# Evacuating the second tile's transposed residual and reordering the Vector engine's second layer-norm and router work for that tile

A Trainium2 kernel in raw Bass, reviewed for correctness before it was run.

## The reference

~~~python
import math
import jax, jax.numpy as jnp
from jax import lax
import numpy as np
D_MODEL = 1024
BATCH = 1
SEQ = 256
DEPTH = 1
HEAD_DIM = 64
N_HEADS_MIX = D_MODEL // HEAD_DIM
N_FOX = N_HEADS_MIX // 2
N_MOBA = N_HEADS_MIX - N_FOX
FOX_W = N_FOX * HEAD_DIM
MOBA_W = N_MOBA * HEAD_DIM
IN_COLS = 3 * FOX_W + N_FOX + 3 * MOBA_W
FOX_Q_BLOCK = 128
MOBA_BLOCK = 256
MOBA_TOPK = 3
MOBA_Q_CHUNK = 16
N_BUCKETS = 32
MAX_DISTANCE = 128
N_MEM = 256
N_CROSS_HEADS = 4
CROSS_HEAD_DIM = D_MODEL // N_CROSS_HEADS
N_EXPERTS = 32
TOP_K = 4
D_EXPERT = D_MODEL
SWIGLU_LIMIT = 7.0
SWIGLU_ALPHA = 1.702
EXPERT_BLOCK = 128
DEEPNORM_ALPHA = (2 * DEPTH) ** 0.25
DEEPNORM_BETA = (8 * DEPTH) ** -0.25
LN_EPS = 1e-5
kernel_name = "fox_moba_hymba_deepnorm_moe"
def layer_norm(x, g, b):
    x32 = x.astype(jnp.float32)
    mu = jnp.mean(x32, axis=-1, keepdims=True)
    var = jnp.mean(jnp.square(x32 - mu), axis=-1, keepdims=True)
    y = (x32 - mu) * lax.rsqrt(var + LN_EPS)
    return (y * g.astype(jnp.float32) + b.astype(jnp.float32)).astype(x.dtype)
def split_heads(t, n_heads, head_dim):
    B, S, _ = t.shape
    return t.reshape(B, S, n_heads, head_dim).transpose(0, 2, 1, 3)
def merge_heads(t):
    B, H, S, d = t.shape
    return t.transpose(0, 2, 1, 3).reshape(B, S, H * d)
def t5_bucket(dist):
    max_exact = N_BUCKETS // 2
    n = jnp.maximum(dist, 0)
    nf = jnp.maximum(n, 1).astype(jnp.float32)
    large = max_exact + (jnp.log(nf / max_exact) / math.log(MAX_DISTANCE / max_exact)
                         * (N_BUCKETS - max_exact)).astype(jnp.int32)
    large = jnp.minimum(large, N_BUCKETS - 1)
    return jnp.where(n < max_exact, n, large)
def fox_attention(q, k, v, log_f):
    B, H, S, d = q.shape
    c = jnp.cumsum(log_f, axis=-1)
    scale = d ** -0.5
    kpos = jnp.arange(S)
    def block(i):
        start = i * FOX_Q_BLOCK
        qb = lax.dynamic_slice_in_dim(q, start, FOX_Q_BLOCK, axis=2)
        cb = lax.dynamic_slice_in_dim(c, start, FOX_Q_BLOCK, axis=2)
        qpos = start + jnp.arange(FOX_Q_BLOCK)
        logits = jnp.einsum('bhqd,bhkd->bhqk', qb, k,
                            preferred_element_type=jnp.float32) * scale
        logits = logits + cb[..., :, None] - c[..., None, :]
        logits = jnp.where(kpos[None, :] <= qpos[:, None], logits, -jnp.inf)
        p = jax.nn.softmax(logits, axis=-1)
        return jnp.einsum('bhqk,bhkd->bhqd', p.astype(v.dtype), v)
    out = lax.map(block, jnp.arange(S // FOX_Q_BLOCK))
    return jnp.moveaxis(out, 0, 2).reshape(B, H, S, d)
def moba_attention(q, k, v, rel_bias):
    B, H, S, d = q.shape
    nblk = -(-S // MOBA_BLOCK)
    pad = nblk * MOBA_BLOCK - S
    kp = jnp.pad(k, ((0, 0), (0, 0), (0, pad), (0, 0)))
    vp = jnp.pad(v, ((0, 0), (0, 0), (0, pad), (0, 0)))
    kb = kp.reshape(B, H, nblk, MOBA_BLOCK, d)
    vb = vp.reshape(B, H, nblk, MOBA_BLOCK, d)
    kmean = jnp.mean(kb.astype(jnp.float32), axis=3)
    n_sel = min(MOBA_TOPK, nblk)
    scale = d ** -0.5
    bias_tab = rel_bias.T.astype(jnp.float32)
    bidx = jnp.arange(B)[:, None, None, None]
    hidx = jnp.arange(H)[None, :, None, None]
    hidx5 = jnp.arange(H)[None, :, None, None, None]
    offs = jnp.arange(MOBA_BLOCK)
    def chunk(ci):
        start = ci * MOBA_Q_CHUNK
        qc = lax.dynamic_slice_in_dim(q, start, MOBA_Q_CHUNK, axis=2)
        qpos = start + jnp.arange(MOBA_Q_CHUNK)
        own = start // MOBA_BLOCK
        gate = jnp.einsum('bhcd,bhnd->bhcn', qc.astype(jnp.float32), kmean)
        gate = jnp.where(jnp.arange(nblk) < own, gate, -jnp.inf)
        gval, sel = lax.top_k(gate, n_sel)
        sel_ok = gval > -jnp.inf
        ks = kb[bidx, hidx, sel]
        vs = vb[bidx, hidx, sel]
        lg_sel = jnp.einsum('bhcd,bhcnkd->bhcnk', qc, ks,
                            preferred_element_type=jnp.float32) * scale
        dist_sel = qpos[None, None, :, None, None] - (sel[..., None] * MOBA_BLOCK + offs)
        lg_sel = lg_sel + bias_tab[hidx5, t5_bucket(dist_sel)]
        lg_sel = jnp.where(sel_ok[..., None], lg_sel, -jnp.inf)
        k_own = lax.dynamic_slice_in_dim(kp, own * MOBA_BLOCK, MOBA_BLOCK, axis=2)
        v_own = lax.dynamic_slice_in_dim(vp, own * MOBA_BLOCK, MOBA_BLOCK, axis=2)
        lg_own = jnp.einsum('bhcd,bhkd->bhck', qc, k_own,
                            preferred_element_type=jnp.float32) * scale
        dist_own = qpos[:, None] - (own * MOBA_BLOCK + offs)[None, :]
        lg_own = lg_own + bias_tab[:, t5_bucket(dist_own)][None]
        lg_own = jnp.where(dist_own >= 0, lg_own, -jnp.inf)
        logits = jnp.concatenate(
            [lg_sel.reshape(B, H, MOBA_Q_CHUNK, n_sel * MOBA_BLOCK), lg_own], axis=-1)
        p = jax.nn.softmax(logits, axis=-1).astype(v.dtype)
        p_sel = p[..., :n_sel * MOBA_BLOCK].reshape(B, H, MOBA_Q_CHUNK, n_sel, MOBA_BLOCK)
        p_own = p[..., n_sel * MOBA_BLOCK:]
        return (jnp.einsum('bhcnk,bhcnkd->bhcd', p_sel, vs)
                + jnp.einsum('bhck,bhkd->bhcd', p_own, v_own))
    out = lax.map(chunk, jnp.arange(S // MOBA_Q_CHUNK))
    return jnp.moveaxis(out, 0, 2).reshape(B, H, S, d)
def hybrid_mixer(x, w_in, b_forget, w_out, rel_bias):
    proj = jnp.einsum('bsd,de->bse', x, w_in)
    cuts = [FOX_W, 2 * FOX_W, 3 * FOX_W, 3 * FOX_W + N_FOX,
            3 * FOX_W + N_FOX + MOBA_W, 3 * FOX_W + N_FOX + 2 * MOBA_W]
    q_f, k_f, v_f, f_logit, q_m, k_m, v_m = jnp.split(proj, cuts, axis=-1)
    log_f = jax.nn.log_sigmoid((f_logit + b_forget).astype(jnp.float32))
    log_f = log_f.transpose(0, 2, 1)
    o_f = fox_attention(split_heads(q_f, N_FOX, HEAD_DIM), split_heads(k_f, N_FOX, HEAD_DIM),
                        split_heads(v_f, N_FOX, HEAD_DIM), log_f)
    o_m = moba_attention(split_heads(q_m, N_MOBA, HEAD_DIM), split_heads(k_m, N_MOBA, HEAD_DIM),
                         split_heads(v_m, N_MOBA, HEAD_DIM), rel_bias)
    o = merge_heads(jnp.concatenate([o_f, o_m.astype(o_f.dtype)], axis=1))
    return jnp.einsum('bse,ed->bsd', o, w_out)
def memory_cross_attention(x, mem, w_q, w_k, w_v, w_o):
    q = split_heads(jnp.einsum('bsd,de->bse', x, w_q), N_CROSS_HEADS, CROSS_HEAD_DIM)
    k = split_heads(jnp.einsum('bmd,de->bme', mem, w_k), N_CROSS_HEADS, CROSS_HEAD_DIM)
    v = split_heads(jnp.einsum('bmd,de->bme', mem, w_v), N_CROSS_HEADS, CROSS_HEAD_DIM)
    logits = jnp.einsum('bhsd,bhmd->bhsm', q, k,
                        preferred_element_type=jnp.float32) * CROSS_HEAD_DIM ** -0.5
    p = jax.nn.softmax(logits, axis=-1).astype(v.dtype)
    o = merge_heads(jnp.einsum('bhsm,bhmd->bhsd', p, v))
    return jnp.einsum('bse,ed->bsd', o, w_o)
def moe_ffn(x, w_router, b_router, w_gate_up, b_gate_up, w_down, b_down):
    B, S, D = x.shape
    T = B * S
    TK = T * TOP_K
    xt = x.reshape(T, D)
    logits = (xt @ w_router + b_router).astype(jnp.float32)
    top_val, top_idx = lax.top_k(logits, TOP_K)
    gates = jax.nn.softmax(top_val, axis=-1)
    e_flat = top_idx.reshape(-1)
    order = jnp.argsort(e_flat)
    e_sorted = e_flat[order]
    counts = jnp.zeros((N_EXPERTS,), jnp.int32).at[e_flat].add(1)
    padded = ((counts + EXPERT_BLOCK - 1) // EXPERT_BLOCK) * EXPERT_BLOCK
    start = jnp.cumsum(counts) - counts
    pend = jnp.cumsum(padded)
    pstart = pend - padded
    rank = jnp.arange(TK, dtype=jnp.int32) - start[e_sorted]
    dest = jnp.zeros((TK,), jnp.int32).at[order].set(pstart[e_sorted] + rank)
    n_blocks = -(-TK // EXPERT_BLOCK) + N_EXPERTS
    n_pad = n_blocks * EXPERT_BLOCK
    slot_token = jnp.full((n_pad,), T, jnp.int32).at[dest].set(
        jnp.arange(TK, dtype=jnp.int32) // TOP_K)
    x_pad = jnp.concatenate([xt, jnp.zeros((1, D), xt.dtype)], axis=0)
    xs = x_pad[slot_token].reshape(n_blocks, EXPERT_BLOCK, D)
    block_expert = jnp.minimum(
        jnp.searchsorted(pend, jnp.arange(n_blocks, dtype=jnp.int32) * EXPERT_BLOCK, side='right'),
        N_EXPERTS - 1)
    def expert_block(args):
        xb, e = args
        h = xb @ w_gate_up[e] + b_gate_up[e]
        g, u = h[:, :D_EXPERT], h[:, D_EXPERT:]
        g = jnp.minimum(g, SWIGLU_LIMIT)
        u = jnp.clip(u, -SWIGLU_LIMIT, SWIGLU_LIMIT)
        glu = g * jax.nn.sigmoid(g * SWIGLU_ALPHA)
        return ((u + 1.0) * glu) @ w_down[e] + b_down[e]
    ys = lax.map(expert_block, (xs, block_expert)).reshape(n_pad, D)
    y = jnp.einsum('tkd,tk->td', ys[dest].reshape(T, TOP_K, D), gates.astype(ys.dtype))
    return y.reshape(B, S, D)
def setup_inputs(seed: int = 0) -> dict:
    key = jax.random.key(seed)
    ks = jax.random.split(key, 24)
    D, L, F, E = D_MODEL, DEPTH, D_EXPERT, N_EXPERTS
    beta = DEEPNORM_BETA
    def nrm(k, shape, scale):
        return jax.random.normal(k, shape, jnp.float32) * scale
    col_scale = jnp.concatenate([
        jnp.ones((2 * FOX_W,), jnp.float32), jnp.full((FOX_W,), beta, jnp.float32),
        jnp.ones((N_FOX + 2 * MOBA_W,), jnp.float32), jnp.full((MOBA_W,), beta, jnp.float32)])
    return {
        "x": nrm(ks[0], (BATCH, SEQ, D), 1.0),
        "mem": nrm(ks[1], (BATCH, N_MEM, D), 1.0),
        "w_in": nrm(ks[2], (L, D, IN_COLS), D ** -0.5) * col_scale,
        "b_forget": 3.0 + nrm(ks[3], (L, N_FOX), 1.0),
        "w_mix_out": nrm(ks[4], (L, D, D), beta * D ** -0.5),
        "rel_bias": nrm(ks[5], (N_BUCKETS, N_MOBA), 0.5),
        "ln1_g": 1.0 + nrm(ks[6], (L, D), 0.02),
        "ln1_b": nrm(ks[7], (L, D), 0.02),
        "w_cq": nrm(ks[8], (L, D, D), D ** -0.5),
        "w_ck": nrm(ks[9], (L, D, D), D ** -0.5),
        "w_cv": nrm(ks[10], (L, D, D), beta * D ** -0.5),
        "w_co": nrm(ks[11], (L, D, D), beta * D ** -0.5),
        "ln2_g": 1.0 + nrm(ks[12], (L, D), 0.02),
        "ln2_b": nrm(ks[13], (L, D), 0.02),
        "w_router": nrm(ks[14], (L, D, E), D ** -0.5),
        "b_router": nrm(ks[15], (L, E), 0.01),
        "w_gate_up": nrm(ks[16], (L, E, D, 2 * F), beta * D ** -0.5),
        "b_gate_up": nrm(ks[17], (L, E, 2 * F), 0.01),
        "w_down": nrm(ks[18], (L, E, F, D), beta * F ** -0.5),
        "b_down": nrm(ks[19], (L, E, D), 0.01),
        "ln3_g": 1.0 + nrm(ks[20], (L, D), 0.02),
        "ln3_b": nrm(ks[21], (L, D), 0.02),
    }
def reference(x, mem, w_in, b_forget, w_mix_out, rel_bias, ln1_g, ln1_b,
              w_cq, w_ck, w_cv, w_co, ln2_g, ln2_b,
              w_router, b_router, w_gate_up, b_gate_up, w_down, b_down,
              ln3_g, ln3_b):
    for l in range(DEPTH):
        h = hybrid_mixer(x, w_in[l], b_forget[l], w_mix_out[l], rel_bias)
        x = layer_norm(DEEPNORM_ALPHA * x + h, ln1_g[l], ln1_b[l])
        h = memory_cross_attention(x, mem, w_cq[l], w_ck[l], w_cv[l], w_co[l])
        x = layer_norm(DEEPNORM_ALPHA * x + h, ln2_g[l], ln2_b[l])
        h = moe_ffn(x, w_router[l], b_router[l], w_gate_up[l], b_gate_up[l],
                    w_down[l], b_down[l])
        x = layer_norm(DEEPNORM_ALPHA * x + h, ln3_g[l], ln3_b[l])
    return x
_drawn_inputs = setup_inputs
def setup_inputs(seed=0):
    import zlib
    import numpy as np
    out = dict(_drawn_inputs(seed))
    spreads = {}
    factors = {'rel_bias': 2.713,
     'b_router': 20.811,
     'b_gate_up': 26.391,
     'b_down': 8.0,
     'ln3_g': 8.725,
     'ln3_b': 8.12}
    for name, (base, spread) in spreads.items():
        noise = np.random.default_rng([zlib.crc32(name.encode()), seed]).standard_normal(out[name].shape)
        drawn = base * np.exp(spread * noise) if base else spread * noise
        out[name] = __import__('jax').numpy.asarray(drawn.astype(out[name].dtype))
    for name, factor in factors.items():
        out[name] = (out[name] * factor).astype(out[name].dtype)
    return out
~~~

## The kernel before

This version failed with a data race:

~~~text
PsumBankConflict: PSUM bank conflict (core 0): DVE READ(bank6) and the earlier Activation READ(bank6) both use PSUM bank 6, partitions 0-31, and nothing orders them: the earlier instruction is Activation instruction #123 and engine DVE is only synchronized with Activation instructions through #122. Two engines may not access one 2048-byte PSUM bank within the same 32-partition quadrant at the same time, reads included and whether or not their bytes overlap (here partitions 0-127 on Activation and 0-127 on DVE): the bank is one single-ported RAM per partition and the hardware does not arbitrate. On trn2 the NEFF runs to completion and NRT reports TRAINIUM_NC_ERROR_TYPE_PSUM_COLLISION (NRT_EXEC_COMPLETED_WITH_ERR, code 1004), a colliding read can return corrupted data and a colliding Activation or DVE write is mostly dropped; measured for every pairing of a PE write, an Activation read or write and a DVE read or write in one block, clean across quadrants and across banks. Order the two with a semaphore wait, or put them on different banks. (neuron-cc's scheduler fences such pairs, in a pass concourse does not run; Tile serializes the accesses to each PSUM bank.)
Prior Instruction I-656 : ACT Activation wait:S[filled6]>=14 out=[dt.float32@L_set+768:[[2048, 128], [1, 256]]] in=[dt.float32@bank6_set+256:[[512, 128], [1, 256]], 0, 1, 0] func=ActivationFunctionType.Copy  update:S[rT_act]++1
[cut]
~~~

Parts that the change does not touch are left out, as marked.

~~~python
import math
from contextlib import ExitStack
import numpy as np
import concourse.bass as bass
from concourse import mybir
P = 128
D = 1024
T = 256
TT = T // P
KD = D // P
HD = 64
NFOX = 8
NMOBA = 8
NH = NFOX + NMOBA
NPAIR = NH // 2
FW = NFOX * HD
NMEM = 256
NCH = 4
CHD = D // NCH
NE = 32
F = D
TOPK = 4
LIMIT = 7.0
SW_ALPHA = 1.702
ALPHA = 2.0 ** 0.25
EPS = 1e-5
NEG = -1e30
HALF = 512
CAP = 64
NBUCKETS, MAXDIST = 32, 128
XB = T // CAP - 1
NQ = NE * XB
MAXX = (T * TOPK) // CAP
NSTEP = NE + MAXX + 2
C_ID = 0
C_AID = C_ID + P
C_TRI = C_AID + P
C_ONE = C_TRI + P
C_STR = C_ONE + P
C_SEL = C_STR + P
C_MASK = C_SEL + P
# ... lines 42 to 44 left out
C_EID = C_IO32 + NE
C_BLK = C_EID + 1
C_EPS = C_BLK + 1
C_STK = C_EPS + 1
C_HM = C_STK + NE
NCONST = C_HM + P
BASE_PAIR = 6
GROUPS = ["qf", "kf", "vf", "qm", "km", "vm", "ck0", "ck1", "cv0", "wo0",
          "wo1", "cv1", "cq0", "cq1", "co0", "co1"]
GSLOTS = 6
CH = 6
GUC = 4
GUJ = KD // GUC
DNJ = KD // (CH - GUC)
SLOT = GUJ * 2 * F
ORDER = [4, 0, 1, 5, 6, 7, 8, 2, 3]
NSLOT = len(ORDER)
OPEN = 2 * NSLOT // CH
OPENING = ([(i, c) for i in range(2) for c in range(GUC)] + [(i, c) for i in range(2) for c in range(GUC, CH)]
           + [(e, c) for e in range(2, OPEN * 2) for c in range(CH)])
RINGED = OPEN * 2 * CH // NSLOT - OPEN * 2
FINAL = {(0, 0): 0, (0, 1): 1, (0, 2): 2, (0, 3): 3, (1, 0): 6, (1, 1): 7, (1, 2): 8, (1, 3): 4,
         (0, 4): 5, (0, 5): 0, (1, 4): 1, (1, 5): 2}
PIECES = [(4, 0, 2), (4, 2, 4), (5, 0, 2), (5, 2, 3), (5, 3, 4)]
# ... lines 69 to 100 left out
MIXER = [("a", 0), ("p", "qm", 0), ("a", 1), ("p", "km", 0), ("a", 2), ("p", "qm", 1), ("a", 3), ("p", "km", 1),
# ... lines 102 to 104 left out
CROSS = [("p", "cq0", 0), ("p", "cq0", 1), ("a", 0), ("p", "cq1", 0), ("a", 1), ("p", "cq1", 1), ("a", 2),
         ("a", 3), ("p", "cv1", 1), ("a", 4), ("a", 5)]
LAST_JOBS = [(4, ("co0", 0)), (5, ("co1", 0)), (6, ("co0", 1)), (7, ("rT", 0, 0)), (0, ("rT", 0, 1)),
             (1, ("rpart", 0)), (2, ("router", 0)), (3, ("rank", 0)),
             (4, ("co1", 1)), (5, ("rT", 1, 0)), (6, ("rT", 1, 1)), (7, ("rpart", 1)),
             (4, ("router", 1)), (5, ("rank", 1))]
def prefix_jobs():
# ... lines 112 to 141 left out
def hybrid_layer(nc, x, mem, w_in, b_forget, w_mix_out, rel_bias, ln1_g, ln1_b, w_cq, w_ck, w_cv, w_co,
# ... lines 143 to 145 left out
    ALU = mybir.AluOpType
    ACT = mybir.ActivationFunctionType
    AX = mybir.AxisListType.X
    JOB, USES = prefix_jobs()
    ctx = ExitStack()
    with ctx:
        ctx.enter_context(nc.allow_non_contiguous_dma("rows of weights, skewed and broadcast rows"))
        def sb(name, shape, dt=f32):
            return ctx.enter_context(nc.sbuf_tensor(name, shape, dt))
        def sem(name):
            return ctx.enter_context(nc.semaphore(name))
        ring = sb("ring", [P, CH, SLOT])
        K = sb("K", [P, NCONST])
# ... lines 159 to 168 left out
        L = sb("L", [P, 4, 512])
        PT = sb("PT", [P, 2, 512])
# ... lines 171 to 196 left out
        M = sb("M", [P, TT, NE])
# ... lines 198 to 200 left out
        E = sb("E", [P, TT, NE])
        gsum = sb("gsum", [P, TT, 2])
        RK = sb("RK", [P, TT, NSTEP])
        GT = sb("GT", [P, TT, NSTEP])
        SEL = sb("SEL", [P, NSTEP])
# ... lines 206 to 215 left out
        S = after[:, 1024:1280].rearrange("p (t c) -> p t c", t=TT)
# ... lines 217 to 240 left out
        ysb = flat_v[:, 512:1536].rearrange("p (i n) -> p i n", i=2)
        rT = after[:, 0:1024].rearrange("p (k t) -> p k t", k=KD)
        gbuf = reg_k[:, 1024:1536]
        ubuf = reg_k[:, 1536:2048]
        sig = reg_v[:, 0, 0:512]
        x1 = reg_v
        ident = K[:, C_ID:C_ID + P]
        bank = [ctx.enter_context(nc.psum_tensor(f"bank{b}", [P, HALF], f32)) for b in range(8)]
        gate_ps, up_ps, xy_ps, tr_ps = bank[0], bank[1], bank[2], bank[3]
        acc = [[bank[4], bank[5]], [bank[6], bank[7]]]
        t5_dram = nc.dram_tensor("t5_rows", (NMOBA, 3 * P), f32).ap()
        c_dram = nc.dram_tensor("c_rows", (NFOX, T), f32).ap()
        filled = [sem(f"filled{b}") for b in range(8)]
        evacuated = [sem(f"evacuated{b}") for b in range(8)]
        ident_in = sem("ident_in")
        const_in = sem("const_in")
        x_in = [sem(f"x{tt}_in") for tt in range(TT)]
        mem_in = sem("mem_in")
        wf_zeroed, wf_in = sem("wf_zeroed"), sem("wf_in")
        first_in = [sem(f"first{n}_in") for n in range(2)]
        rel_in = sem("rel_in")
        rel_one = sem("rel_one")
        lncol_in = sem("lncol_in")
        ln_in = [sem(f"ln{i}_in") for i in range(3)]
        router_in = sem("router_in")
        bgu_in = sem("bgu_in")
        bdn_in = sem("bdn_in")
        t5_stored = sem("t5_stored")
        t5_in = sem("t5_in")
        group_in = [sem(f"group_in{s}") for s in range(GSLOTS)]
        zeroed = sem("zeroed")
        dve_step = sem("dve_step")
        act_step = sem("act_step")
        fz_ready = sem("fz_ready")
        fl_ready = sem("fl_ready")
        logits_max = sem("logits_max")
        exp_done = sem("exp_done")
        rsum_ready = sem("rsum_ready")
        probs_ready = sem("probs_ready")
        c8_ready = sem("c8_ready")
        c_stored, c_in, decay_ready = sem("c_stored"), sem("c_in"), sem("decay_ready")
        rT_act = sem("rT_act")
        xhat_act, nmr1_ready = sem("xhat_act"), sem("nmr1_ready")
        var_ready = sem("var_ready")
        std_ready = sem("std_ready")
        xhat_ready = sem("xhat_ready")
        gained = sem("gained")
        ln_out = sem("ln_out")
        gw_ready, gsum_ready = sem("gw_ready"), sem("gsum_ready")
        nmr_ready, xn_ready, gained2 = sem("nmr_ready"), sem("xn_ready"), sem("gained2")
        gained2_dve = sem("gained2_dve")
        x2_pool, x2_dve = sem("x2_pool"), sem("x2_dve")
        s_tile0_ready = sem("s_tile0_ready")
        ntop_ready = sem("ntop_ready")
        gexp_ready = sem("gexp_ready")
        mask_ready = sem("mask_ready")
        rep_ready = sem("rep_ready")
        cand_ready = sem("cand_ready")
        pq_ready = sem("pq_ready")
        tab_done, tab_sb, pos_done, over_done = sem("tab_done"), sem("tab_sb"), sem("pos_done"), sem("over_done")
        tables_ready = sem("tables_ready")
        moe_zeroed = sem("moe_zeroed")
        slot_in = [sem(f"slot_in{n}") for n in range(NSLOT)]
        lent_in, ahead_in, ahead2_in, opened = sem("lent_in"), sem("ahead_in"), sem("ahead2_in"), sem("opened")
        piece_in = [sem(f"piece_in{j}") for j in range(len(PIECES))]
        chunks_used = sem("chunks_used")
        s_ready = sem("s_ready")
        sg_ready = sem("sg_ready")
        bsel_ready = sem("bsel_ready")
        xgTa_done, xgTb_done = sem("xgTa_done"), sem("xgTb_done")
        xgTa_sb, xgTb_sb = sem("xgTa_sb"), sem("xgTb_sb")
        gu_done, gu_read = sem("gu_done"), sem("gu_read")
        g_ready, sig_ready, gs_ready, h_ready = sem("g_ready"), sem("sig_ready"), sem("gs_ready"), sem("h_ready")
        hT_done, hT_sb = sem("hT_done"), sem("hT_sb")
        y_done, y_sb = sem("y_done"), sem("y_sb")
        sgT_done, sgT_sb = sem("sgT_done"), sem("sgT_sb")
        tile_done, further_done = sem("tile_done"), sem("further_done")
        nmr3_ready, xhat3_ready = sem("nmr3_ready"), sem("xhat3_ready")
        gained3, gained3_pool = sem("gained3"), sem("gained3_pool")
        biased, biased_pool = sem("biased"), sem("biased_pool")
        stored = sem("stored")
        def wait_bank(eng, name):
            b, n = JOB[name]
# ... lines 324 to 343 left out
        FOX_BASE = {"qf": 0, "kf": FW, "vf": 2 * FW}
        MOBA_BASE = 3 * FW + NFOX
        MOBA = {"qm": MOBA_BASE, "km": MOBA_BASE + FW, "vm": MOBA_BASE + 2 * FW}
# ... lines 347 to 533 left out
        def _(act):
# ... lines 535 to 539 left out
            def load_ln(i, g, b):
                act.dma_start(lng[i], g.to_broadcast([P, D])).then_inc(ln_in[i], 16)
                act.dma_start(lnb[i], b.to_broadcast([P, D])).then_inc(ln_in[i], 16)
            def copy(name, dst, src=None, scale=1.0):
                wait_filled(act, name)
                evac(nc.scalar.activation(dst, B(name)[:, :] if src is None else src, ACT.Copy, scale=scale), name)
            def two(name):
                return B(name)[:, :].rearrange("p (a t) -> p a t", a=2)
            act.dma_start(x_nat[:, 1, :], x[0, P:2 * P, :]).then_inc(x_in[1], 16)
            for j in (0, 2):
                copy(("xT", j), reg_b[:, 2 * j:2 * j + 2, :], B(("xT", j))[:, :].rearrange("p (a t) -> p a t", a=2))
            copy(("qf", 0), qT[:, 0:2, :], two(("qf", 0)), HD ** -0.5)
            copy(("qf", 1), qT[:, 2:4, :], two(("qf", 1)), HD ** -0.5)
            copy(("t5", 0), t5row, B(("t5", 0))[0:NMOBA, 0:3 * P])
            wait_evacuated(act, ("t5", 0))
            act.dma_start(t5_dram, t5row).then_inc(t5_stored, 16)
# ... lines 556 to 562 left out
            for j in (0, 2):
                copy(("mT", j), reg_c[:, 2 * j:2 * j + 2, :], B(("mT", j))[:, :].rearrange("p (a t) -> p a t", a=2))
            act.wait_ge(t5_stored, 16)
            wait_filled(act, ("mT", 3))
            act.dma_start(t5t, bass.AP(t5_dram.tensor, t5_dram.offset, [[1, P], [3 * P, NMOBA], [1, 2 * P]])).then_inc(t5_in, 16)
            copy(("vf", 0), reg_v[:, 0, 0:HALF])
            def evac_projection(g, j):
                if g == "qm":
                    copy((g, j), qT[:, 4 + 2 * j:6 + 2 * j, :], two((g, j)), HD ** -0.5)
                elif (g, j) == ("vm", 0):
                    copy((g, j), reg_v[:, 0, HALF:D])
                elif g[:2] == "cv":
                    c = int(g[2]) * HALF
                    copy((g, j), vc[:, j, c:c + HALF])
                elif g[:2] == "cq" and j == 0:
                    i = 4 * int(g[2])
                    copy((g, j), qcT[:, i:i + 2, :], B((g, j))[:, :].rearrange("p (a t) -> p a t", a=2), CHD ** -0.5)
            def exps(h, wid, src=None):
                act.wait_ge(logits_max, h + 1)
# ... lines 582 to 586 left out
            for what, *n in MIXER:
# ... lines 588 to 594 left out
                if 0 <= s - 1 < NPAIR:
                    for h in (2 * (s - 1), 2 * (s - 1) + 1):
                        copy(("pt", h), probsT[h % 4], B(("pt", h))[:, 0:3 * P])
                if 0 <= s - 2 < NPAIR:
                    i = s - 2
                    copy(("o", i), oT[:, i, :], B(("o", i))[:, 0:T])
                if s < NPAIR:
                    for h in (2 * s, 2 * s + 1):
# ... lines 603 to 617 left out
            act.wait_ge(const_in, 16)
            std(0, 0)
            std(0, 1)
            act.wait_ge(nmr1_ready, 1)
            nc.scalar.activation(x1[:, 1, HALF:D], x1[:, 1, HALF:D], ACT.Identity, scale=rstd[:, 0, 1, 1:2],
                                 bias=nmr[:, 1:2]).then_inc(xhat_act, 1)
            evac_projection("cv1", 0)
            xT_copy("x1T", 0, 0)
            xT_copy("x1T", 0, 1)
            for what, *n in CROSS:
                if what == "p":
                    evac_projection(*n)
                    continue
                s = n[0]
                if s < NCH:
                    evac(exps(NH + s, [(0, 256), (256, 512)], B(("cqk", s))), ("cqk", s))
                if 0 <= s - 1 < NCH:
                    h = s - 1
                    if h >= 2:
                        wait_filled(act, ("co", h - 2))
                    copy(("cpt", h), PT[:, h % 2, :])
                if 0 <= s - 2 < NCH:
                    h = s - 2
                    copy(("co", h), ocT[:, 2 * h:2 * h + 2, :], B(("co", h))[:, :].rearrange("p (a t) -> p a t", a=2))
            act.wait_ge(ln_out, TT)
            load_ln(1, ln2_g, ln2_b)
            nc.scalar.activation(warm[:, 1:2], K[:, C_EPS:C_EPS + 1], ACT.Sqrt)
            for r in range(4):
                act.dma_start(bgu[r * NE:(r + 1) * NE, :], b_gate_up[0][:, r * HALF:(r + 1) * HALF]).then_inc(bgu_in, 16)
            def normalise(tt, half):
                cols = slice(half * HALF, (half + 1) * HALF)
                act.wait_ge(nmr_ready, tt + 1)
                nc.scalar.activation(x2[:, tt, cols], x1[:, tt, cols], ACT.Identity, scale=rstd[:, 1, tt, 1:2],
                                     bias=nmr[:, tt:tt + 1]).then_inc(xn_ready, 1)
            def four(name):
                return B(name)[:, :].rearrange("p (k t) -> p k t", k=4)
            std(1, 0)
            for half in range(2):
                normalise(0, half)
            copy(("rT", 0, 0), rT[:, 0:4, :], four(("rT", 0, 0)))
            copy(("rT", 1, 0), rT[:, 0:4, :], four(("rT", 1, 0)))
            wait_filled(act, ("rT", 1, 1))
            nc.scalar.activation(rT[:, 6:8, :], four(("rT", 1, 1))[:, 2:4, :], ACT.Copy).then_inc(rT_act, 1)
            std(1, 1)
            nc.scalar.activation(warm[:, 2:3], K[:, C_EPS:C_EPS + 1], ACT.Exp)
            act.wait_ge(ntop_ready, 1)
            for tt in range(TT):
                last = nc.scalar.activation(E[:, tt, :], lg[:, tt, :], ACT.Exp, bias=ntop[:, tt:tt + 1])
            last.then_inc(gexp_ready, 1)
            nc.scalar.activation(warm[:, 3:4], K[:, C_EPS:C_EPS + 1], ACT.Sigmoid)
            def evac_xgT(half, m):
                act.wait_ge((xgTa_done, xgTb_done)[half], m)
                nc.scalar.activation(xgT[:, 4 * half:4 * half + 4, :],
                                     (xy_ps, tr_ps)[half][:, :].rearrange("p (k c) -> p k c", k=4),
                                     ACT.Copy).then_inc((xgTa_sb, xgTb_sb)[half], 1)
            evac_xgT(0, 1)
            evac_xgT(1, 1)
            def pair(p, last=False):
                for i in range(2):
                    act.wait_ge(g_ready, p * 2 + (i + 1))
                    nc.scalar.activation(sig, gbuf, ACT.Sigmoid, scale=SW_ALPHA).then_inc(sig_ready, 1)
                    if i == 0:
                        act.wait_ge(sgT_done, p + 1)
                        nc.scalar.activation(SgT[:, :, :], xy_ps[:, :].rearrange("p (i t) -> p i t", i=2),
                                             ACT.Copy).then_inc(sgT_sb, 1)
                    elif not last:
                        evac_xgT(1, p + 2)
                        evac_xgT(0, p + 2)
                    act.wait_ge(hT_done, p * 2 + (i + 1))
                    nc.scalar.activation(hT_last if last and i == 1 else hT, tr_ps[:, :], ACT.Copy).then_inc(hT_sb, 1)
            act.wait_ge(x2_pool, 2)
            act.wait_ge(x2_dve, 2)
            load_ln(2, ln3_g, ln3_b)
            act.wait_ge(moe_zeroed, 1)
            act.dma_start(bdn[0:NE, :], b_down[0]).then_inc(bdn_in, 16)
            for i in range(2):
                act.wait_ge(g_ready, i + 1)
                nc.scalar.activation(sig, gbuf, ACT.Sigmoid, scale=SW_ALPHA).then_inc(sig_ready, 1)
                if i == 0:
                    act.wait_ge(sgT_done, 1)
                    nc.scalar.activation(SgT[:, :, :], xy_ps[:, :].rearrange("p (i t) -> p i t", i=2),
                                         ACT.Copy).then_inc(sgT_sb, 1)
                act.wait_ge(hT_done, i + 1)
                nc.scalar.activation(hT, tr_ps[:, :], ACT.Copy).then_inc(hT_sb, 1)
            evac_xgT(0, 2)
            evac_xgT(1, 2)
# ... lines 704 to 724 left out
        def _(dve):
            steps = [0]
            def chain(ins):
                steps[0] += 1
                ins.then_inc(dve_step, 1)
                dve.wait_ge(dve_step, steps[0])
            def copy(name, dst, src=None):
                wait_filled(dve, name)
                evac(nc.vector.tensor_copy(dst, B(name)[:, :] if src is None else src), name)
# ... lines 734 to 737 left out
            for j in (1, 3):
                copy(("xT", j), reg_b[:, 2 * j:2 * j + 2, :], two(("xT", j)))
            copy(("fpart", 0), fpart, B(("fpart", 0))[:, 0:T])
            wait_filled(dve, ("f", 0))
            dve.wait_ge(wf_in, 32)
# ... lines 743 to 751 left out
            nc.vector.tensor_tensor_scan(c8[0:NFOX, P:3 * P], K[0:NFOX, C_ONE:C_ONE + 1].to_broadcast([NFOX, T]),
                                         fz[:, 2, :], 0.0, ALU.mult, ALU.subtract).then_inc(c8_ready, 1)
            copy(("kf", 0), kT[:, 0:2, :], two(("kf", 0)))
            copy(("kf", 1), kT[:, 2:4, :], two(("kf", 1)))
            for j in (1, 3):
                copy(("mT", j), reg_c[:, 2 * j:2 * j + 2, :], two(("mT", j)))
            copy(("vf", 1), reg_v[:, 1, 0:HALF])
            name = ("cT", 0)
            wait_filled(dve, name)
            evac(nc.vector.tensor_scalar(ccol[:, :, :], B(name)[:, 0:T].rearrange("p (a h) -> p a h", a=TT)[:, :, 0:NFOX],
                                         -1.0, None, ALU.mult), name)
            def evac_projection(g, j):
                if g == "km":
                    copy((g, j), kT[:, 4 + 2 * j:6 + 2 * j, :], two((g, j)))
                elif (g, j) == ("vm", 1):
                    copy((g, j), reg_v[:, 1, HALF:D])
                elif g[:2] == "ck":
                    i = 4 * int(g[2]) + 2 * j
                    copy((g, j), kcT[:, i:i + 2, :], two((g, j)))
                elif g[:2] == "cq" and j == 1:
                    i = 4 * int(g[2]) + 2
# ... lines 773 to 844 left out
                        last = nc.vector.tensor_scalar(reg_b[:, 4 + k, tt * P:(tt + 1) * P], B(name)[:, k * P:(k + 1) * P],
                                                       lncol[:, 2 * i, 4 + k:5 + k], lncol[:, 2 * i + 1, 4 + k:5 + k],
                                                       ALU.mult, ALU.add)
                    evac(last, name)
            wait_filled(dve, ("o", NH // 2 - 1))
            residual(0, x_nat, x1, ("wo0", "wo1"), "x1T")
            dve.wait_ge(zeroed, 1)
            nc.vector.tensor_copy(SEL[:, 0:NE], K[:, C_STK:C_STK + NE])
            for what, *item in CROSS:
                if what == "p":
                    evac_projection(*item)
                    continue
                h = item[0]
                if 1 <= h <= NCH:
                    wait_evacuated(dve, ("cqk", h - 1))
                    nc.vector.reciprocal(rsums[:, NH + h - 1, :], psums[:, NH + h - 1, :]).then_inc(rsum_ready, 1)
                    dve.wait_ge(rsum_ready, NH + h)
                    for tt in range(TT):
                        tile = L[:, (NH + h - 1) % 4, tt * NMEM:(tt + 1) * NMEM]
                        last = nc.vector.tensor_scalar(tile, tile, rsums[:, NH + h - 1, tt:tt + 1], None, ALU.mult)
                    last.then_inc(probs_ready, 1)
                if h < NCH:
                    name = ("cqk", h)
                    wait_filled(dve, name)
                    nc.vector.tensor_reduce(out=negmax[:, NH + h, :], in_=two(name), op=ALU.max, axis=AX,
                                            negate=True).then_inc(logits_max, 1)
            dve.wait_ge(gw_ready, 1)
            nc.vector.tensor_reduce(out=gsum2[:, :, :], in_=gbw[:, :, :, :].rearrange("p s k e -> p s e k"), op=ALU.add,
                                    axis=AX).then_inc(gsum_ready, 1)
            dve.wait_ge(router_in, 32)
            name = ("gw", 0)
            wait_filled(dve, name)
            nc.vector.tensor_copy(gcol[:, :], B(name)[:, 0:NE])
            evac(nc.vector.tensor_tensor(brow[:, :], B(name)[:, NE:2 * NE], brow[:, :], ALU.add), name)
            wait_evacuated(dve, name)
            def scaled(tt):
                inverse_std(1, tt)
                chain(nc.vector.tensor_scalar(nmr[:, tt:tt + 1], mv[:, 1, tt, 0:1], rstd[:, 1, tt, 1:2], -1.0,
                                              ALU.mult, ALU.mult))
                nc.vector.scalar_tensor_tensor(out=lgb[:, tt, :], in0=gcol[:, :], scalar=nmr[:, tt:tt + 1], in1=brow[:, :],
                                               op0=ALU.mult, op1=ALU.add).then_inc(nmr_ready, 1)
            def rT_copy(tt):
                name = ("rT", tt, 1)
                copy(name, rT[:, 4:8, :], B(name)[:, :].rearrange("p (k t) -> p k t", k=4))
            def rpart_copy(tt):
                copy(("rpart", tt), rsb[:, tt, :], B(("rpart", tt))[:, 0:P])
            def logits(tt):
                name = ("router", tt)
                wait_filled(dve, name)
                dve.wait_ge(nmr_ready, tt + 1)
                evac(nc.vector.scalar_tensor_tensor(out=lg[:, tt, :], in0=B(name)[:, 0:NE], scalar=rstd[:, 1, tt, 1:2],
                                                    in1=lgb[:, tt, :], op0=ALU.mult, op1=ALU.add), name)
                wait_evacuated(dve, name)
                chain(nc.vector.max(top[:, tt, :], lg[:, tt, :]))
            def mask(tt):
                chain(nc.vector.max_index(topi[:, tt, :], top[:, tt, :], lg[:, tt, :]))
                chain(nc.vector.tensor_copy(topf[:, tt, :], topi[:, tt, :]))
                io32 = K[:, C_IO32:C_IO32 + NE]
                chain(nc.vector.tensor_tensor(eq4[:, tt, :, :],
                                              io32.rearrange("p (j e) -> p j e", j=1).to_broadcast([P, TOPK, NE]),
                                              topf[:, tt, 0:TOPK].rearrange("p (j e) -> p j e", e=1).to_broadcast([P, TOPK, NE]),
                                              ALU.is_equal))
                nc.vector.tensor_reduce(out=M[:, tt, :], in_=eq4[:, tt, :, :].rearrange("p j e -> p e j"), op=ALU.add,
                                        axis=AX).then_inc(mask_ready, 1)
            def ranks(tt):
                name = ("rank", tt)
                wait_filled(dve, name)
                dve.wait_ge(mask_ready, tt + 1)
                evac(nc.vector.tensor_tensor(RK[:, tt, 0:NE], B(name)[:, 0:NE], M[:, tt, :], ALU.mult), name)
                wait_evacuated(dve, name)
            dve.wait_ge(ln_out, TT)
            residual_half(1, x1, x1, ("co0", 0), 0, 0)
            chain(residual_half(1, x1, x1, ("co1", 0), 0, 1))
            variance(1, 0)
            scaled(0)
            residual_half(1, x1, x1, ("co0", 1), 1, 0)
            rT_copy(0)
            rpart_copy(0)
            logits(0)
            mask(0)
            io64 = K[:, C_IO64:C_IO64 + CAP]
            def places(dst, p, gates, tiles=range(TT)):
                for i in range(2):
                    for tt in tiles:
                        rk = RK[:, tt, bass.ds(p * 2 + i, 1)]
                        if gates:
                            last = nc.vector.tensor_scalar(
                                dst[:, tt, i * P:(i + 1) * P].rearrange("p (h c) -> p h c", h=2),
                                io64.rearrange("p (h c) -> p h c", h=1).to_broadcast([P, 2, CAP]), rk,
                                GT[:, tt, bass.ds(p * 2 + i, 1)], ALU.is_equal, ALU.mult)
                        else:
                            last = nc.vector.tensor_scalar(dst[:, tt, i * CAP:(i + 1) * CAP], io64, rk, None, ALU.is_equal)
                return last
            def select(i, step):
                nc.vector.tensor_scalar(bsel[:, i, :], K[:, C_HM:C_HM + P], SEL[:, bass.ds(step, 1)], None,
                                        ALU.mult).then_inc(bsel_ready, 1)
            ranks(0)
            places(S, 0, False, (0,)).then_inc(s_tile0_ready, 1)
            for i in range(2):
                select(i, i)
            chain(residual_half(1, x1, x1, ("co1", 1), 1, 1))
            variance(1, 1)
            name = ("rT", 1, 1)
            copy(name, rT[:, 4:6, :], B(name)[:, :].rearrange("p (k t) -> p k t", k=4)[:, 0:2, :])
            rpart_copy(1)
            scaled(1)
            def gain2(half):
                cols = slice(half * HALF, (half + 1) * HALF)
                nc.vector.scalar_tensor_tensor(out=x2[:, 1, cols], in0=x1[:, 1, cols], scalar=mv[:, 1, 1, 0:1],
                                               in1=lng[1][:, cols], op0=ALU.subtract, op1=ALU.mult).then_inc(gained2_dve, 1)
            def scale_and_bias2(half):
                cols = slice(half * HALF, (half + 1) * HALF)
                dve.wait_ge(gained2_dve, half + 1)
                nc.vector.scalar_tensor_tensor(out=x2[:, 1, cols], in0=x2[:, 1, cols], scalar=rstd[:, 1, 1, 1:2],
                                               in1=lnb[1][:, cols], op0=ALU.mult, op1=ALU.add).then_inc(x2_dve, 1)
            dve.wait_ge(ln_in[1], 32)
            gain2(0)
            logits(1)
            nc.vector.tensor_scalar(ntop[:, :], top[:, :, 0], -1.0, None, ALU.mult).then_inc(ntop_ready, 1)
            mask(1)
            scale_and_bias2(0)
            ranks(1)
            places(S, 0, False, (1,)).then_inc(s_ready, 1)
            gain2(1)
            scale_and_bias2(1)
            dve.wait_ge(gexp_ready, 1)
            for tt in range(TT):
                last = nc.vector.scalar_tensor_tensor(out=E[:, tt, :], in0=E[:, tt, :], scalar=1.0, in1=M[:, tt, :],
                                                      op0=ALU.mult, op1=ALU.mult, accum_out=gsum[:, tt, 0:1])
            chain(last)
            chain(nc.vector.reciprocal(gsum[:, :, 1], gsum[:, :, 0]))
            for tt in range(TT):
                last = nc.vector.tensor_scalar(GT[:, tt, 0:NE], E[:, tt, :], gsum[:, tt, 1:2], None, ALU.mult)
            chain(last)
            def further_blocks():
                dve.wait_ge(tab_done, 1)
                nc.vector.tensor_copy(repT[:, :, :], xy_ps[0:NQ, :].rearrange("p (j t) -> p j t", j=2)).then_inc(tab_sb, 1)
                dve.wait_ge(tab_sb, 1)
                chain(nc.vector.tensor_reduce(out=cand[:, 0:1], in_=repT[:, 0, :], op=ALU.max, axis=AX))
                chain(nc.vector.tensor_scalar(repT[:, 0, :], repT[:, 0, :], K[0:NQ, C_BLK:C_BLK + 1], None, ALU.subtract))
                nc.vector.tensor_scalar(cand[:, 1:2], cand[:, 0:1], K[0:NQ, C_BLK:C_BLK + 1], None, ALU.is_gt).then_inc(cand_ready, 1)
                dve.wait_ge(cand_ready, 1)
                dve.wait_ge(pos_done, 1)
                chain(nc.vector.tensor_copy(cand[:, 2:3], xy_ps[0:NQ, 0:1]))
                nc.vector.tensor_scalar(Pq[:, :], K[0:NQ, C_IO32:C_IO32 + MAXX], cand[:, 2:3], cand[:, 1:2],
                                        ALU.is_equal, ALU.mult).then_inc(pq_ready, 1)
                dve.wait_ge(over_done, 1)
                ov = xy_ps
                for tt in range(TT):
                    nc.vector.tensor_copy(RK[:, tt, NE:NE + MAXX], ov[:, tt * MAXX:(tt + 1) * MAXX])
                    nc.vector.tensor_copy(GT[:, tt, NE:NE + MAXX], ov[:, (2 + tt) * MAXX:(3 + tt) * MAXX])
                nc.vector.tensor_copy(SEL[:, NE:NE + MAXX], ov[:, 4 * MAXX:5 * MAXX])
                nc.vector.tensor_copy(ctl[:, 0:MAXX], ov[0:1, 5 * MAXX:6 * MAXX])
                nc.vector.tensor_scalar(ctl[:, MAXX:MAXX + 1], ov[0:1, 6 * MAXX:6 * MAXX + 1], 0.5, 0.25,
                                        ALU.mult, ALU.add).then_inc(tables_ready, 1)
                dve.wait_ge(tables_ready, 1)
            for b in range(XB):
                nc.vector.tensor_copy(rep[:, 0, :, b * NE:(b + 1) * NE], RK[:, :, 0:NE])
                last = nc.vector.tensor_copy(rep[:, 1, :, b * NE:(b + 1) * NE], GT[:, :, 0:NE])
# ... lines 1004 to 1095 left out
        def _(pe):
# ... lines 1097 to 1296 left out
                    h = s - 1
                    name = ("cpt", h)
                    wait_bank(pe, name)
                    pe.wait_ge(probs_ready, NH + h + 1)
                    for m in range(2):
                        for tt in range(TT):
                            last = nc.tensor.transpose(B(name)[:, m * T + tt * P:m * T + (tt + 1) * P],
                                                       L[:, h % 4, tt * NMEM + m * P:tt * NMEM + (m + 1) * P], ident)
                    fill(last, name)
                if 0 <= s - 2 < NCH:
                    h = s - 2
                    name = ("co", h)
                    wait_bank(pe, name)
                    for tt in range(2):
                        wait_evacuated(pe, (f"cv{h // 2}", tt))
                    wait_evacuated(pe, ("cpt", h))
                    for a in range(2):
                        for m in range(2):
                            last = mm(B(name)[:, a * T:(a + 1) * T], vc[:, m, h * CHD + a * P:h * CHD + (a + 1) * P],
                                      PT[:, h % 2, m * T:(m + 1) * T], start=(m == 0), stop=(m == 1))
                    fill(last, name)
            def cross_arrived(k):
                if k % 2 == 0:
                    wait_evacuated(pe, ("co", k // 2))
            name = ("gw", 0)
            wait_bank(pe, name)
            pe.wait_ge(gsum_ready, 1)
            fill(mm(B(name)[:, 0:2 * NE], one, gsum2[:, :, :].rearrange("p s e -> p (s e)"), start=True, stop=True), name)
            def transpose_residual(tt, half):
                name = ("rT", tt, half)
                wait_bank(pe, name)
                wait_evacuated(pe, ("co" + str(half), tt))
                for j in range(4):
                    k = 4 * half + j
                    last = nc.tensor.transpose(B(name)[:, j * P:(j + 1) * P], x1[:, tt, k * P:(k + 1) * P], ident)
                fill(last, name)
            def router_part(tt, half):
                name = ("rpart", tt)
                if half == 0:
                    wait_bank(pe, name)
                wait_evacuated(pe, ("rT", tt, half))
                if (tt, half) == (1, 1):
                    pe.wait_ge(rT_act, 1)
                for j in range(4):
                    k = 4 * half + j
                    last = mm(B(name)[j * NE:(j + 1) * NE, 0:P], gbw[:, 0, k, :], rT[:, k, :],
                              start=(half == 0), stop=(half == 1), skip_group_check=True)
                if half == 1:
                    fill(last, name)
            def router(tt):
                name = ("router", tt)
                wait_bank(pe, name)
                wait_evacuated(pe, ("rpart", tt))
                fill(mm(B(name)[:, 0:NE], rsb[:, tt, :], K[:, C_STK:C_STK + NE], start=True, stop=True), name)
            def rank_of_first_tile():
                wait_bank(pe, ("rank", 1))
                mm(B(("rank", 1))[:, 0:NE], one, M[:, 0, :], start=True, stop=False)
            def rank(tt):
                name = ("rank", tt)
                if tt == 0:
                    wait_bank(pe, name)
                pe.wait_ge(mask_ready, tt + 1)
                fill(mm(B(name)[:, 0:NE], tri, M[:, tt, :], start=(tt == 0), stop=True), name)
            def gather(half, tiles=range(TT)):
                for tt in tiles:
                    for j in range(4):
                        k = 4 * half + j
                        d = (k // GUJ) * GUJ * P + k % GUJ
                        last = mm((xy_ps, tr_ps)[half][:, j * P:(j + 1) * P], x2[:, tt, d:d + GUJ * (P - 1) + 1:GUJ],
                                  S[:, tt, :], start=(tt == 0 and j == 0), stop=(tt == TT - 1), skip_group_check=True)
                if TT - 1 in tiles:
                    last.then_inc((xgTa_done, xgTb_done)[half], 1)
            tokens_out("co0", 0, ocT, cross_arrived)
            tokens_out("co1", 0, ocT)
            tokens_out("co0", 1, ocT)
            transpose_residual(0, 0)
            transpose_residual(0, 1)
            tokens_out("co1", 1, ocT, between={
                1: [lambda: router_part(0, 0), lambda: router_part(0, 1), lambda: transpose_residual(1, 0)],
                3: [lambda: router(0)],
                5: [lambda: router_part(1, 0)],
                6: [lambda: rank(0)]})
            transpose_residual(1, 1)
            wait_evacuated(pe, ("router", 0))
# ... lines 1381 to 1565 left out
            def pair(p, stage, with_base=False):
# ... lines 1567 to 1597 left out
                if stage == "further":
# ... lines 1599 to 1601 left out
                    done.then_inc(further_done, 1)
            wait_evacuated(pe, ("rT", 0, 1))
            wait_evacuated(pe, ("rpart", 0))
            rank_of_first_tile()
# ... lines 1606 to 1631 left out
INS = ["x", "mem", "w_in", "b_forget", "w_mix_out", "rel_bias", "ln1_g", "ln1_b", "w_cq", "w_ck", "w_cv", "w_co",
       "ln2_g", "ln2_b", "w_router", "b_router", "w_gate_up", "b_gate_up", "w_down", "b_down", "ln3_g", "ln3_b"]
def kernel(**inputs):
# ... lines 1635 to 1639 left out
    args = [nc.dram_tensor(n, a.shape, mybir.dt.from_np(a.dtype), kind="ExternalInput").ap() for n, a in arrays.items()]
    out = nc.dram_tensor("out", (1, T, D), mybir.dt.float32, kind="ExternalOutput").ap()
# ... lines 1642 to 1645 left out
~~~

## The change

The change gives the whole evacuation of PSUM job `("rT", 1, 1)` to the Scalar engine, so one engine reads that bank and the extra semaphore `rT_act` is no longer needed. The Vector engine keeps only the first tile's copy, in `rT_copy()`. While the Scalar engine copies and the Tensor engine forms the second tile's router partials, the Vector engine runs the first half of the layer-norm gain, `gain2(0)`. It then picks up `rpart_copy(1)`, `scaled(1)` and `logits(1)`.

~~~diff
--- before.py
+++ after.py
@@ -278,9 +278,8 @@
         rsum_ready = sem("rsum_ready")
         probs_ready = sem("probs_ready")
         c8_ready = sem("c8_ready")
         c_stored, c_in, decay_ready = sem("c_stored"), sem("c_in"), sem("decay_ready")
-        rT_act = sem("rT_act")
         xhat_act, nmr1_ready = sem("xhat_act"), sem("nmr1_ready")
         var_ready = sem("var_ready")
         std_ready = sem("std_ready")
         xhat_ready = sem("xhat_ready")
@@ -655,10 +654,9 @@
             for half in range(2):
                 normalise(0, half)
             copy(("rT", 0, 0), rT[:, 0:4, :], four(("rT", 0, 0)))
             copy(("rT", 1, 0), rT[:, 0:4, :], four(("rT", 1, 0)))
-            wait_filled(act, ("rT", 1, 1))
-            nc.scalar.activation(rT[:, 6:8, :], four(("rT", 1, 1))[:, 2:4, :], ACT.Copy).then_inc(rT_act, 1)
+            copy(("rT", 1, 1), rT[:, 4:8, :], four(("rT", 1, 1)))
             std(1, 1)
             nc.scalar.activation(warm[:, 2:3], K[:, C_EPS:C_EPS + 1], ACT.Exp)
             act.wait_ge(ntop_ready, 1)
             for tt in range(TT):
@@ -882,10 +880,10 @@
                 chain(nc.vector.tensor_scalar(nmr[:, tt:tt + 1], mv[:, 1, tt, 0:1], rstd[:, 1, tt, 1:2], -1.0,
                                               ALU.mult, ALU.mult))
                 nc.vector.scalar_tensor_tensor(out=lgb[:, tt, :], in0=gcol[:, :], scalar=nmr[:, tt:tt + 1], in1=brow[:, :],
                                                op0=ALU.mult, op1=ALU.add).then_inc(nmr_ready, 1)
-            def rT_copy(tt):
-                name = ("rT", tt, 1)
+            def rT_copy():
+                name = ("rT", 0, 1)
                 copy(name, rT[:, 4:8, :], B(name)[:, :].rearrange("p (k t) -> p k t", k=4))
             def rpart_copy(tt):
                 copy(("rpart", tt), rsb[:, tt, :], B(("rpart", tt))[:, 0:P])
             def logits(tt):
@@ -917,9 +915,9 @@
             chain(residual_half(1, x1, x1, ("co1", 0), 0, 1))
             variance(1, 0)
             scaled(0)
             residual_half(1, x1, x1, ("co0", 1), 1, 0)
-            rT_copy(0)
+            rT_copy()
             rpart_copy(0)
             logits(0)
             mask(0)
             io64 = K[:, C_IO64:C_IO64 + CAP]
@@ -943,12 +941,8 @@
             for i in range(2):
                 select(i, i)
             chain(residual_half(1, x1, x1, ("co1", 1), 1, 1))
             variance(1, 1)
-            name = ("rT", 1, 1)
-            copy(name, rT[:, 4:6, :], B(name)[:, :].rearrange("p (k t) -> p k t", k=4)[:, 0:2, :])
-            rpart_copy(1)
-            scaled(1)
             def gain2(half):
                 cols = slice(half * HALF, (half + 1) * HALF)
                 nc.vector.scalar_tensor_tensor(out=x2[:, 1, cols], in0=x1[:, 1, cols], scalar=mv[:, 1, 1, 0:1],
                                                in1=lng[1][:, cols], op0=ALU.subtract, op1=ALU.mult).then_inc(gained2_dve, 1)
@@ -958,8 +952,10 @@
                 nc.vector.scalar_tensor_tensor(out=x2[:, 1, cols], in0=x2[:, 1, cols], scalar=rstd[:, 1, 1, 1:2],
                                                in1=lnb[1][:, cols], op0=ALU.mult, op1=ALU.add).then_inc(x2_dve, 1)
             dve.wait_ge(ln_in[1], 32)
             gain2(0)
+            rpart_copy(1)
+            scaled(1)
             logits(1)
             nc.vector.tensor_scalar(ntop[:, :], top[:, :, 0], -1.0, None, ALU.mult).then_inc(ntop_ready, 1)
             mask(1)
             scale_and_bias2(0)
@@ -1334,10 +1330,8 @@
                 name = ("rpart", tt)
                 if half == 0:
                     wait_bank(pe, name)
                 wait_evacuated(pe, ("rT", tt, half))
-                if (tt, half) == (1, 1):
-                    pe.wait_ge(rT_act, 1)
                 for j in range(4):
                     k = 4 * half + j
                     last = mm(B(name)[j * NE:(j + 1) * NE, 0:P], gbw[:, 0, k, :], rT[:, k, :],
                               start=(half == 0), stop=(half == 1), skip_group_check=True)
~~~

## The check

The check is the build for the chip, then a run in the instruction-level simulator with its race detector on. The run must end, and the outputs must be finite and agree with the reference within bounds. The ways it can end:

A. it passes
B. a data race: two accesses to the same memory (SBUF, PSUM or DRAM) that nothing orders, a PSUM bank conflict among them
C. a semaphore race: a wait that different increments can meet, or an increment or clear that is not ordered with a wait and can change what the wait sees
D. deadlock or hang: instructions wait on each other for ever, whether the build finds the cycle, the simulator stops, or the run times out
E. NaN or inf turns up in an output or on the way
F. wrong values: finite, but they differ from the reference by more than the check allows
G. a read of memory that was never written or still holds another tile's data, or an access out of bounds
H. the build refuses the kernel: no space, an operand or instruction that the hardware rules do not allow, or a check of the builder such as low-precision accumulation
I. the chip stops the program with an error

## The review, before the run

**Bank 6, the old fault.** The only reader of `("rT", 1, 1)` is now ACT: `copy(("rT", 1, 1), rT[:, 4:8, :], four(("rT", 1, 1)))`. The bank's previous job, `("co0", 1)`, is read by DVE. PE's `wait_bank` in `transpose_residual` separates the two, and ACT then waits for the fill. The bank conflict is closed.

**Evacuation count.** There is still one increment of bank 6's semaphore for this job, now from ACT. It is ordered after DVE's earlier increment through PE. `router_part(1, 1)` waits with `wait_evacuated(pe, ("rT", tt, half))`, which now covers all four k blocks, so dropping `rT_act` is sound. No use of it remains in the lines shown.

**rT[:, 4:8], WAR and WAW.** DVE writes it for tile 0 and PE reads it in `router_part(0, 1)`. That precedes `transpose_residual(1, 1)` in PE order. ACT writes only after that fill, so both orders hold. The shapes agree, four blocks of 128 columns on each side.

**Deadlock.**
- ACT's copy needs PE's transposes, which need `("co1", 1)` evacuated. DVE does that before reaching `rpart_copy(1)`.
- `rpart_copy(1)` needs PE, which needs ACT's copy.
- `std(1, 1)` follows that copy on ACT and needs only the variance, already issued.
- `scaled(1)` still precedes `logits(1)`, which waits `nmr_ready >= 2`.
- No cycle is found.

**Banks 7, 4 and 5.** `("rpart", 1)` goes into bank 7 after ACT's `("rT", 0, 0)`. `("router", 1)` goes into bank 4 after `("co1", 1)` and the rpart copy. `("rank", 1)` goes into bank 5 after `("rT", 1, 0)`. All are unchanged.

**gain2(0), the place to trust least.** It reads `scalar=mv[:, 1, 1, 0:1]`, the mean that `variance(1, 1)` leaves on DVE. Before the change, the sequence was `variance(1, 1)`, the rT copy, `rpart_copy(1)`, `scaled(1)`, then `gain2(0)`. `scaled(1)` begins with `inverse_std(1, tt)`, which needs ACT's `std(1, 1)`, and that needs the variance. DVE therefore learned that its own write of `mv` was complete by way of ACT, before `gain2(0)` read it.

Now the sequence is `variance(1, 1)`, `dve.wait_ge(ln_in[1], 32)`, `gain2(0)`. The wait in between is on a DMA that ACT issued earlier, and it says nothing about the variance instruction. `chain(residual_half(1, x1, x1, ("co1", 1), 1, 1))` completes before `variance`, so it covers x1 and the statistics but not `mv`.

Program order on one engine does not settle this. The Trainium skill's VectorE page reports a `[P,1]` statistic used as the next op's per-partition scalar being read stale when no semaphore lies between. This kernel protects every other such pair with `chain` or a named wait, for example `dve.wait_ge(gained2_dve, half + 1)`.

The body of `variance` is not shown. If it ends in a bare `.then_inc(var_ready, 1)` for ACT, the read is unordered. That is the natural form, because every earlier DVE reader came after `std_ready`. If it waits on its own step, the move is safe.

**Other operands of gain2(0).** `x1[:, 1, 0:512]` comes from the `("co0", 1)` residual and is covered by the later chain. `lng[1]` is covered by `ln_in[1]`. The aliasing of `x2[:, 1]` is not visible. Its write now comes before DVE's wait for the last router partials, which is a small extra risk. The later `scale_and_bias2(0)` comes after `scaled(1)`, so its `rstd` is ready.

**Numerics.** The arithmetic is unchanged and only the order differs. In the simulator a race would be reported before any wrong value.

Chances: A 30, B 62, C 2, D 2, E 0.5, F 1.5, G 1, H 0.5, I 0.5.

Forecast: B.

## The result

The version failed with a data race.

~~~text
RaceCondition: Single-core race (core 0)
READ(mv) without proper synchronization with prior op WRITE(mv) which is DVE instruction #174, but this READ is only synchronized with DVE instructions through #173.
Prior Instruction I-1119 : DVE BNStatsAggregate wait:S[dve_step]>=13 out=[dt.float32@mv_set+6:[[12, 128], [1, 2]]] in=[dt.float32@stats_set+36:[[72, 128], [1, 12]]]  update:S[var_ready]++1
Current Instruction I-1121 : DVE TensorScalarPtr wait:S[ln1_in]>=32 out=[dt.float32@reg_a_set+1024:[[2048, 128], [1, 512]]] in=[dt.float32@reg_v_set+1024:[[2048, 128], [1, 512]], dt.float32@mv_set+6:[[12, 128], [1, 1]], dt.float32@x_nat_set:[[2048, 128], [1, 512]]] op0=AluOpType.subtract reverse0=False op1=AluOpType.mult reverse1=False apply_transpose=False is_tensor_scalar_addr=False is_scalar_tensor_tensor=True is_tensor_tensor_scan=False negate_second_output=False  update:S[gained2_dve]++1
~~~

## The repair

A later version passed the same check. Against the failing version:

~~~diff
--- before.py
+++ after.py
@@ -946,18 +946,19 @@
                 cols = slice(half * HALF, (half + 1) * HALF)
                 nc.vector.scalar_tensor_tensor(out=x2[:, 1, cols], in0=x1[:, 1, cols], scalar=mv[:, 1, 1, 0:1],
                                                in1=lng[1][:, cols], op0=ALU.subtract, op1=ALU.mult).then_inc(gained2_dve, 1)
             def scale_and_bias2(half):
                 cols = slice(half * HALF, (half + 1) * HALF)
                 dve.wait_ge(gained2_dve, half + 1)
                 nc.vector.scalar_tensor_tensor(out=x2[:, 1, cols], in0=x2[:, 1, cols], scalar=rstd[:, 1, 1, 1:2],
                                                in1=lnb[1][:, cols], op0=ALU.mult, op1=ALU.add).then_inc(x2_dve, 1)
             dve.wait_ge(ln_in[1], 32)
+            dve.wait_ge(var_ready, TT + 2)
             gain2(0)
             rpart_copy(1)
             scaled(1)
             logits(1)
             nc.vector.tensor_scalar(ntop[:, :], top[:, :, 0], -1.0, None, ALU.mult).then_inc(ntop_ready, 1)
             mask(1)
             scale_and_bias2(0)
             ranks(1)
             places(S, 0, False, (1,)).then_inc(s_ready, 1)
~~~

## Why

**The fault.** The change moved `rpart_copy(1)` and `scaled(1)` from before `gain2(0)` to after it. The remaining order on the Vector engine is `variance(1, 1)`, then `dve.wait_ge(ln_in[1], 32)`, then `gain2(0)`.

`gain2(0)` takes `scalar=mv[:, 1, 1, 0:1]`, the mean that `variance(1, 1)` has just written. No wait between the two depends on that write.

**How the message comes about.**
- The prior instruction is a `BNStatsAggregate` that writes `mv_set+6`, two elements. A partition's row of `mv` is 12 elements, which fits three norms by two tiles by two values. Norm 1, tile 1 starts at (1·2 + 1)·2 = 6, so this is the mean and variance of `variance(1, 1)`.
- That instruction waits `S[dve_step]>=13` and posts only `S[var_ready]++1`. The `chain` around the last residual half therefore orders everything up to it, but not its own result.
- The current instruction subtracts a scalar at `mv_set+6`, multiplies, and increments `gained2_dve`. That is `gain2(0)`. Its wait is `S[ln1_in]>=32`, on two loads that the Scalar engine issued.
- The write is instruction #174 of the Vector engine. The engine is known to have finished only through #173, so the read is one instruction short.

In the old order, `scaled(1)` stood in between and began with `inverse_std(1, tt)`. That body is left out. If it waits for the Scalar engine's `std(1, 1)`, which in turn needs `var_ready`, the Vector engine learned there that its own statistics had landed. This is an inference. The earlier version failed on bank 6 at a Vector read, and no run of it shows `gain2(0)` being checked.

**The repair.** One line is added: `dve.wait_ge(var_ready, TT + 2)`. `TT` is 2, so the wait is for 4. The printed calls for norm 1 are `variance(1, 0)` and `variance(1, 1)`; the Scalar engine's `std(0, 0)` and `std(0, 1)` point to two earlier ones for norm 0, whose code is left out. The message shows that `variance(1, 1)` adds one. If each of the other three also adds one and nothing else has posted the semaphore by then, the value 4 is reached only when the fourth has completed.

The wait stands directly before `gain2(0)`, so on that count the read cannot start until the mean is in SBUF. This is a real ordering on the producer's own completion, and it does not merely silence the check. It needs no new semaphore, because `variance(1, 1)` already posts `var_ready`.

**What the repair leaves alone.** The repair touches no other line, and the later version passed. These parts of the change therefore pass the check as they stand:
- the Scalar engine's full copy of `("rT", 1, 1)`;
- the removal of `rT_act`;
- the narrowed `rT_copy()`;
- the later place of `rpart_copy(1)` and `scaled(1)`, once the added wait supplies the order that `scaled(1)` appears to have given.

The bank 6 conflict of the earlier version does not return.

**Not settled.** The bodies of `variance` and `inverse_std` are not printed. Moving `gain2(0)` back behind `scaled(1)` would probably also restore the order, but that is not run.

## On a chip

It can do harm: the Trainium skill's page "VectorE: DVE Perf Modes" reports, from measurement on trn2, that a `[P,1]` statistic used as the next Vector op's per-partition scalar is read stale when no semaphore lies between, and a stale mean here would spoil the first 512 columns of `x2` for the second tile. That measurement used `tensor_reduce`, not `BNStatsAggregate`, and one intervening Vector op removed the effect. Whether it strikes here also depends on whether the `ln_in[1]` wait is already met; no run on a chip is shown.

## The review in hindsight

The forecast and the cause were right. The deciding step was to ask what the moved lines had been ordering besides their own data: "DVE therefore learned that its own write of `mv` was complete by way of ACT, before `gain2(0)` read it." The review then checked what the one remaining wait stands for, a load by ACT, and refused to count program order on the engine as an ordering.

Its condition on the hidden body, "If it ends in a bare `.then_inc(var_ready, 1)` for ACT, the read is unordered", is what the message shows: `update:S[var_ready]++1` and no wait in the reader that covers it. Its reading of the `chain` as covering x1 and the statistics but not `mv` agrees with "only synchronized with DVE instructions through #173".

The extra risk it named for the aliasing of `x2[:, 1]` did not come true. The later version keeps that early write and passes.

## What to carry to other kernels

When instructions are moved earlier or later on an engine such as the Vector engine, list every operand of the instruction that now comes first and find the wait or explicit drain that covers each one's last writer and, for what it writes, the earlier readers too; a wait that used to lie between may have carried an ordering that nobody wrote down. Same-engine program order is not such a wait on the Vector engine, least of all for a `[P,1]` statistic used as the next scalar. A wait on an unrelated load orders that load and what had to finish before it was issued; check whether the write in question is among these. If the producer already increments a semaphore, check whether a wait on it by the reader's engine can supply the missing order, and count every increment to see that the value cannot be reached before the producer completes.
